# A change to a kernel

A Trainium2 kernel in raw Bass. Each change is traced through the code before it is run; then its result is given, and at the end why.

## The inputs

From the reference program:

~~~python
D_MODEL = 1024
BATCH = 1
SEQ = 256
DEPTH = 1
GRID_W = 64
CTX_LEN = 256
N_MIXERS = 2
MIXER_DELTA = 0
MIXER_HYENA = 1
N_DELTA_LAYERS = (DEPTH - MIXER_DELTA + N_MIXERS - 1) // N_MIXERS
N_HYENA_LAYERS = (DEPTH - MIXER_HYENA + N_MIXERS - 1) // N_MIXERS
EPS = 1e-6
DN_HEAD_DIM = 128
DN_HEADS = D_MODEL // DN_HEAD_DIM
DN_INNER = DN_HEADS * DN_HEAD_DIM
DN_CONV = 5
DN_CHUNK = 64
DN_CHUNK_LOG2 = 6
DN_PROJ = 4 * DN_INNER + 4 * DN_HEADS
HY_WIDTH = D_MODEL
HY_SHORT = 3
HY_BANDS = 16
HY_EMB = 1 + 2 * HY_BANDS
HY_FF = 64
HY_FAST = 0.3
HY_SLOW = 1.5
HY_TARGET = 1e-2
PEER_HEADS = 8
PEER_NKEYS = 128
PEER_EXPERTS = PEER_NKEYS * PEER_NKEYS
PEER_DK = 256
PEER_TOPK = 16
PEER_BLOCK = 128
DEPTH_2 = 2
D_MIX = D_MODEL
SSD_WIDTH = D_MIX // 2
SSD_HEAD_DIM = 64
SSD_HEADS = SSD_WIDTH // SSD_HEAD_DIM
SSD_GROUPS = 2
SSD_STATE = 64
SSD_CONV = 4
SSD_CONV_DIM = SSD_WIDTH + 2 * SSD_GROUPS * SSD_STATE
SSD_CHUNK = 128
DT_MIN = 0.001
DT_MAX = 0.1
HGRN_WIDTH = D_MIX // 4
def setup_inputs(seed=0):
    out = dict(first_inputs(seed))
    for name, value in second_inputs(seed + 1).items():
        if name != "x":
            out[name + "_2"] = value
    return out
def setup_inputs(seed=0):
    import zlib
    import numpy as np
    out = dict(_drawn_inputs(seed))
    spreads = {}
    factors = {'norm_g': 3.61,
     'dn_norm_g': 5.266,
     'norm_mix_g_2': 3.36,
     'norm_ffn_g_2': 3.298,
     'final_norm_g_2': 2.896,
     'conv_b_2': 6.155,
     'ssd_d_2': 2.807,
     'ssd_norm_g_2': 5.566,
     'hgrn_lower_bounds_2': 6.656,
     'hgrn_norm_g_2': 8.0,
     'b_grp_2': 6.705,
     'b_exp_2': 5.292}
    for name, (base, spread) in spreads.items():
        noise = np.random.default_rng([zlib.crc32(name.encode()), seed]).standard_normal(out[name].shape)
        drawn = base * np.exp(spread * noise) if base else spread * noise
        out[name] = jnp.asarray(drawn.astype(out[name].dtype))
    for name, factor in factors.items():
        out[name] = (out[name] * factor).astype(out[name].dtype)
    return out
~~~

## The kernel

This version passes the check below. Parts that the changes do not touch are left out, as marked.

~~~python
from contextlib import ExitStack
import numpy as np
import concourse.bass as bass
from concourse import mybir
F32 = mybir.dt.float32
U32 = mybir.dt.uint32
F32R = mybir.dt.float32r
ALU = mybir.AluOpType
ACT = mybir.ActivationFunctionType
AX = mybir.AxisListType.X
P = 128
T = 256
NT = T // P
D = 1024
KC = D // P
EPS = 1e-6
CW = 512
SLOT = KC * CW
# ... lines 19 to 24 left out
PH, NK, TOPK = 8, 128, 16
LAYERS = 2
SSD_H, HG_H, RE_H, HD = 8, 4, 4, 64
TAPS2 = 4
GATE_FLOOR = 1e-30
NGRP, EPG, NEXP, FE = 4, 8, 32, 256
# ... lines 31 to 33 left out
def shape_constants():
# ... lines 35 to 48 left out
    for lev in range(LEVELS):
        half, size = 1 << lev, 2 << lev
# ... lines 51 to 61 left out
    half = HD // 2
# ... lines 63 to 77 left out
    out, at = [], {}
    n = 0
    for k, v in parts.items():
        at[k] = (n, v.shape[1])
# ... lines 82 to 85 left out
class Steps:
    def __init__(self, sem, names, base=0, done=None):
        self.sem, self.names, self.at = sem, names, {n: base + i + 1 for i, n in enumerate(names)}
        assert len(self.at) == len(names)
        self.n, self.base, self.done = 0, base, done if done is not None else [base]
    def mark(self, ins, name):
        assert self.names[self.n] == name, (self.n, self.names[self.n], name)
        assert self.done[0] == self.base + self.n
        self.done[0] += 1
        self.n += 1
        ins.then_inc(self.sem, 1)
    def wait(self, eng, name):
        eng.wait_ge(self.sem, self.at[name])
# ... lines 99 to 110 left out
def build(nc, io):
    ctx = ExitStack()
    with ctx:
# ... lines 114 to 119 left out
        ring = sb("ring", [P, WORDS])
# ... lines 121 to 132 left out
        ident, ones, iota = cst[:, 0:P], cst[:, P:2 * P], cst[:, 2 * P:3 * P]
        X_at = taken[0]
        X = fixed(NT * D).rearrange("p (t d) -> p t d", t=NT)
        hT_at = taken[0]
        hT = fixed(KC * T).rearrange("p (k t) -> p k t", k=KC)
# ... lines 138 to 142 left out
        PS = ctx.enter_context(nc.psum_tensor("PS", [P, 8, 512], F32))
        def arena(off, *shape):
            n = int(np.prod(shape))
            v = ring[:, RB + off:RB + off + n]
            if len(shape) == 1:
                return v
            names = "abcd"[:len(shape)]
            return v.rearrange(f"p ({' '.join(names)}) -> p {' '.join(names)}",
                               **{names[i]: shape[i] for i in range(1, len(shape))})
        MOD = arena(26624, 6, D)
# ... lines 153 to 158 left out
        def steps(who, names):
            st = Steps(s_steps[who], names, n_steps[who], steps_done[who])
# ... lines 161 to 182 left out
        def ring_loads(src, count):
            first = len(free_at)
# ... lines 185 to 196 left out
        GRP = 4
# ... lines 198 to 208 left out
        def mod_chunk(bank, chunk, k, cond):
            for j in range(GRP):
                ins = nc.tensor.matmul(PS[32 * j:32 * j + 32, bank, :], cond, chunk[:, j, :], start=k == 0, stop=False,
                                       tile_position=(0, 32 * j))
            return ins
        def mod_bias(bank, bias):
            for j in range(GRP):
                ins = nc.tensor.matmul(PS[32 * j:32 * j + 32, bank, :], ones[0:1, 0:32], bias[:, j, :], start=False, stop=True,
                                       tile_position=(0, 32 * j))
# ... lines 218 to 237 left out
        def ada_stage():
# ... lines 239 to 244 left out
            cols, A = arena(5128, 2, 2, KC), arena(5160, 2, KC)
# ... lines 246 to 259 left out
            def pool(e, c):
                e.dma_start(X, io["x"].rearrange("o (t p) d -> p (o t) d", p=P)).then_inc(s_x, 16)
# ... lines 262 to 292 left out
            def dve(e, c):
# ... lines 294 to 305 left out
                pe_s.wait(e, "cols")
                dv_s.mark(nc.vector.tensor_copy(cols.rearrange("p w v k -> p k v w"),
                                                PS[:, 2, 0:4 * KC].rearrange("p (k v w) -> p k v w", k=KC, v=2)), "cols")
                dv_s.wait(e, "cols")
                ac_s.wait(e, ("ev", 2 * NT - 1, 1))
                dv_s.wait(e, ("ev", 2 * NT - 1, 0))
                dv_s.mark(nc.vector.scalar_tensor_tensor(A, cols[:, :, 1, :], 1.0, bc(gcol, 1, 2), ALU.add, ALU.mult), "A")
# ... lines 313 to 318 left out
            def pe(e, c):
# ... lines 320 to 341 left out
                strips = ident.rearrange("p (v h w x) -> p v h w x", v=2, h=2, w=2)
# ... lines 343 to 354 left out
        def out_norm_stage(tag, rows, rT, first, gain, tmp, pool, mods, sc, sh, dest, A, sq, HN, split=None, logits=None, early=None):
# ... lines 356 to 366 left out
            def cols(s):
# ... lines 368 to 370 left out
            def pe(e, c):
# ... lines 372 to 376 left out
                def product(t, s):
                    ring_wait(e, first + s)
# ... lines 379 to 408 left out
            def act(e, c):
# ... lines 410 to 422 left out
                def second_half(t):
                    squares(t, 1)
                    ac_s.wait(e, ("half", t))
                    ac_s.mark(A_.activation(sm[:, 8 + t:9 + t], sm[:, 2 * t + 1:2 * t + 2], ACT.Sqrt, bias=sm[:, 4 + t:5 + t],
                                            scale=1.0 / D), ("rt", t))
                def out(t):
                    pe_s.wait(e, ("hT", t, 1))
# ... lines 430 to 437 left out
                ac_s.wait(e, ("half", 0))
# ... lines 439 to 447 left out
            def dve(e, c):
# ... lines 449 to 462 left out
                def out(t):
                    pe_s.wait(e, ("hT", t, 0))
# ... lines 465 to 489 left out
        gate = arena(24576, NT, D)
# ... lines 491 to 661 left out
        V, K = ([(w, t, b) for b in range(2) for t in range(NQ)] for w in "vk")
# ... lines 663 to 738 left out
        def dve_dn2(e, c):
# ... lines 740 to 776 left out
            dn2_pe.wait(e, "G")
            c(D_.tensor_copy(Gc, tr_bank("G")[:, 0:64].rearrange("p (t c) -> p t c", t=NQ)))
            c(D_.tensor_copy(Gtot, tr_bank("G")[:, 64:128].rearrange("p (t c) -> p t c", t=NQ)))
# ... lines 780 to 786 left out
        def pe_dn2(e, c):
# ... lines 788 to 805 left out
            def sums(g):
                if g:
                    dn2_ac.wait(e, ("rt", g - 1))
                for j in range(4):
                    i = 4 * g + j
                    dn2_ac.wait(e, ("sq", i))
                    dn2_pe.mark(nc.tensor.matmul(PS[32 * j:32 * j + 32, 0, :], ones[:, 0:32], sq[:, j, :], start=True, stop=True,
                                                 tile_position=(0, 32 * j)), ("ss", i))
# ... lines 814 to 855 left out
                    nc.tensor.matmul(tr_bank("G")[:, o:o + 8], MASK[m], g16[:, t, d * 8:d * 8 + 8], start=True, stop=True)
                ins = nc.tensor.matmul(tr_bank("G")[:, 64 + t * 16:80 + t * 16], ones, g16[:, t, :], start=True, stop=True)
# ... lines 858 to 873 left out
        HB = DN_BLOCK
# ... lines 875 to 882 left out
        for spans in (((2 * DN_H * P, RB - 2 * DN_H * P),), ((RB, 8192), (RB + 26624, 2 * D))):
            take = carve(*spans)
            B = {n: take(P) for n in ("DT", "Araw", "kb", "vb", "kd", "qg0", "qg1", "qa0", "qa1", "tf", "wT", "vn")}
# ... lines 886 to 903 left out
        def cols(d, gi):
# ... lines 905 to 956 left out
        def half(u):
            return slice(HB * u, HB * u + HB)
        def up(d):
            return 1 - d
        def dl_pe_prog(e, c):
            T_ = nc.tensor
            def mm(o, a, b_, start=True, stop=True):
                return T_.matmul(o, a, b_, start=start, stop=stop)
            def blocks(o, a, b_, h):
                for u in range(2):
                    ins = T_.matmul(o[half(u), h, :], a[half(u), h, :], b_[half(u), h, :], start=True, stop=True,
                                    tile_position=(HB * u, HB * u))
# ... lines 969 to 1019 left out
            def operands(d, r):
                B = buf[d]
# ... lines 1022 to 1054 left out
            def inverse(gi):
                for d in range(2):
                    B, i, j = buf[d], up(d), d
# ... lines 1058 to 1066 left out
                for d in range(2):
                    B, j = buf[d], d
# ... lines 1069 to 1074 left out
            def recurrence(gi):
# ... lines 1076 to 1086 left out
                for d in range(2):
                    dl_ac[d].wait(e, (gi, "vn"))
                    if with_x(gi):
                        B = buf[d]
# ... lines 1091 to 1196 left out
        def dl_dve_prog(e, c):
# ... lines 1198 to 1263 left out
            def update(gi):
# ... lines 1265 to 1267 left out
                    dl_dv[d].mark(V.tensor_tensor(s, s, per_head(egl, d, gi), ALU.mult), (gi, "sg"))
                for d in range(2):
                    s = state[:, d, heads(gi), :]
                    dl_pe[d].wait(e, (gi, "ds"))
                    dl_dv[d].wait(e, (gi, "sg"))
# ... lines 1273 to 1365 left out
        def pool_delta(e, c):
            blank = ring[:, spare_at + 5 * P:spare_at + 5 * P + CW]
            c(nc.gpsimd.memset(blank, 0.0))
            for home in y_homes:
                e.dma_start(home.rearrange("(p a) (b d) -> p (a b) d", p=P, d=CW),
                            blank.unsqueeze(1).broadcast_to([P, 4 * D // CW, CW])).then_inc(s_blank, 16)
# ... lines 1372 to 1416 left out
        S = arena(6144, NT, NPH, NK)
# ... lines 1418 to 1464 left out
        def row_out(e, g):
            e.dma_start(mod_row[8 + GRP * g:8 + GRP * g + GRP, :],
                        ring[0:P:32, spare_at + g % 2 * CW:spare_at + (g % 2 + 1) * CW]).then_inc(s_lrow[g % 2], 16)
# ... lines 1468 to 1471 left out
        def pe_pq(e, c):
            def scores(names):
                e.wait_ge(s_pk, 16)
                for x in names:
# ... lines 1476 to 1480 left out
                    at = 0
# ... lines 1482 to 1534 left out
        def dve_pq(e, c):
# ... lines 1536 to 1563 left out
            def ranks(h0):
# ... lines 1565 to 1579 left out
            def pick(h0):
                hs = slice(h0, h0 + HH)
                picked = partf[:, :, :, hs, :].rearrange("p a t h k -> p (a t) (h k)")
                at = [(three[:, a, t], U1h[:, t, hs, a, :]) for a in range(2) for t in range(NT)]
# ... lines 1584 to 1625 left out
        G = arena(0, NK, T)
        GQ = 4
# ... lines 1628 to 1640 left out
        def load_w(sp):
            for m in range(NG0 * KC):
# ... lines 1643 to 1646 left out
                if k == 2:
                    first = 8 + GRP * (NG0 + g)
                    sp.dma_start(w_bias.rearrange("p n c -> p (n c)"),
                                 io["mod_b"][first:first + GRP].rearrange("n c -> (n c)").unsqueeze(0)).then_inc(s_wb, 16)
# ... lines 1651 to 1653 left out
        def dve_g(e, c):
            def equal(n):
                if n >= NHOT:
                    e.wait_ge(s_gmm, n - NHOT + 1)
                nc.vector.tensor_tensor(hot[:, n % NHOT], iota.unsqueeze(1).unsqueeze(1).broadcast_to([P, 2, GQ, P]),
                                        bc(idx[:, 0:2, n * GQ:n * GQ + GQ], 3, P), ALU.is_equal).then_inc(s_equal, 1)
            def scale(n):
                at, t = act_rows(n), n * GQ
                row = hot[:, n % NHOT, 1, at:GQ, :]
                e.wait_ge(s_equal, n + 1)
                nc.vector.tensor_tensor(row, row, bc(idx[:, 2, t + at:t + GQ], 2, P), ALU.mult).then_inc(s_scaled, 1)
# ... lines 1665 to 1670 left out
            nc.vector.tensor_tensor(xs_lo, hT, xs_hi32, ALU.subtract).then_inc(s_xlo, 1)
# ... lines 1672 to 1694 left out
        def act_g(e, c):
# ... lines 1696 to 1703 left out
            for n in range(NGR):
# ... lines 1705 to 1713 left out
                if n == NGR // 2:
                    e.wait_ge(s_px, 16)
                    nc.scalar.copy(xs_hi, hT).then_inc(s_xhi, 1)
# ... lines 1717 to 1723 left out
        def pool_g(e, c):
            e.dma_start(x_home, X.rearrange("p t d -> p (t d)")).then_inc(s_px, 16)
# ... lines 1726 to 1777 left out
        def pool_x(e, c):
            e.wait_ge(s_use, NPART - 2)
            e.dma_start(X.rearrange("p t d -> p (t d)"), x_home).then_inc(s_px, 16)
# ... lines 1781 to 1834 left out
        def pe_x(e, c):
# ... lines 1836 to 1846 left out
            def y(m, n, s, mm, start=False, stop=False):
# ... lines 1848 to 1850 left out
                for t in range(NT):
                    for h in range(2):
                        cols, tk = slice(h * CW, (h + 1) * CW), slice(t * P, (t + 1) * P)
# ... lines 1854 to 1865 left out
        def tail_stage(tag, gain, off, final=None, mix=None, gb_mix=None, store=None, loaded=()):
# ... lines 1867 to 1878 left out
            def cols(s):
# ... lines 1880 to 1882 left out
            def act(e, c):
# ... lines 1884 to 1889 left out
                def first_half(t):
# ... lines 1891 to 1893 left out
                    ac_s.wait(e, ("half", t))
# ... lines 1895 to 1907 left out
                def out(t):
                    if mix is not None:
                        pe_s.wait(e, ("hT", t, 1))
# ... lines 1911 to 1920 left out
            def dve(e, c):
# ... lines 1922 to 1945 left out
                def mix_norm(t):
                    ac_s.wait(e, ("rt2" if two else "rt", t))
                    at = 12 + t if two else 8 + t
# ... lines 1949 to 1951 left out
                def out(t):
                    pe_s.wait(e, ("hT", t, 0))
# ... lines 1954 to 2015 left out
            else:
                s_out = sem("s_store")
                def sp_store(sp):
                    for t in range(NT):
                        dv_s.wait(sp, ("n", t))
                        sp.dma_start(store[t], X[:, t, :]).then_inc(s_out, 16)
# ... lines 2022 to 2030 left out
        s_raw, raw_sum = [sem(f"e_raw{q}") for q in range(16)], [0] * 16
# ... lines 2032 to 2036 left out
        for layer in range(LAYERS):
            L = f"l{layer}_"
# ... lines 2039 to 2080 left out
            def proj(L=L, layer=layer, first_in=first_in):
# ... lines 2082 to 2201 left out
                def act(e, c):
                    A = nc.scalar
                    for u in range(NU):
                        if u < 4:
                            A.copy(xhi[:, 2 * u:2 * u + 2, :], hT[:, 2 * u:2 * u + 2, :]).then_inc(s_xhi, 1)
# ... lines 2207 to 2313 left out
            def mixers(L=L):
# ... lines 2315 to 2333 left out
                def compact(m):
                    for ch in range(NT):
                        for hp in range(2):
                            for j in range(4):
                                cols = slice(32 * j, 32 * j + 32)
                                for r in range(2):
# ... lines 2340 to 2346 left out
                                    at = ((2 * ch + hp) * nlev + lev) * 32
                                    ins = nc.tensor.matmul(PS[cols, bank + r, at:at + 32], a, b, start=True, stop=True,
                                                           tile_position=(HD * r, 32 * j))
                    return ins
                oT = arena(21940, KC, T)
                def values(seg, val, bank, heads):
                    for h in heads:
                        cols, r = slice(h * HD, (h + 1) * HD), HD * (h % 2)
# ... lines 2355 to 2363 left out
                def pe(e, c):
# ... lines 2365 to 2413 left out
                    for ch in range(NT):
                        for hp in range(2):
                            for r in range(2):
                                rows, at = slice(r * HD, r * HD + HD), (2 * ch + hp) * P
                                x6, x5 = EX[rows, 2 * hp + ch, 6, :], EX[rows, 2 * hp + ch, 5, :]
                                nc.tensor.matmul(PS[0:64, 4 + r, at + 64:at + P], x6[:, 0:64], x6[:, 64:P], start=True, stop=True,
                                                 tile_position=(HD * r, 0))
                                for b in (0, 64):
                                    ins = nc.tensor.matmul(PS[b:b + 32, 4 + r, at + b + 32:at + b + 64], x5[:, b:b + 32],
                                                           x5[:, b + 32:b + 64], start=True, stop=True,
                                                           tile_position=(HD * r, b))
# ... lines 2425 to 2443 left out
                    ac_s.wait(e, "place")
# ... lines 2445 to 2519 left out
                def dve(e, c):
# ... lines 2521 to 2531 left out
                    for lev in range(LEVELS):
                        if lev in (0, 4):
                            ac_s.wait(e, ("ex", lev // 4, 3))
                        half, size = 1 << lev, 2 << lev
# ... lines 2536 to 2581 left out
                    for t in range(NT):
                        pe_s.wait(e, ("st", t))
# ... lines 2584 to 2622 left out
            def router_logits(e, t, s_rt=s_rt, wrt=wrt):
                e.wait_ge(s_rt, 48)
                for k in range(KC):
                    ins = nc.tensor.matmul(PS[:, 0, t * 36:(t + 1) * 36], hT[:, k, t * P:(t + 1) * P], wrt[:, k, :],
# ... lines 2627 to 2629 left out
            out_pe = out_norm_stage(L + "out", MIX, arena(18868, KC, T), first_wo2, MOD[:, 2, :], arena(21940, CW),
                                    pool=load_router, mods=2 + 2 * layer, sc=MOD[:, 4, :], sh=MOD[:, 3, :], dest=hT,
                                    A=arena(23552, D), sq=arena(25600, D), HN=arena(26624, NT, D),
                                    logits=router_logits, early=early)
            NXR, NRAW, CHW = 3, 16, SLOT // 2
# ... lines 2635 to 2643 left out
                     one[3], quad[3]]
            def block_of(ranks):
                r = ranks[0]
                return (4 * min(r, NTWO) + 2 * min(r, NONE) + min(r, NPAIR) + r) // 4
            blocks, final_block = [], {}
            for ranks in items:
                n = 2 if ranks[0] < NTWO else 1
                blocks += [(block_of(ranks) + j, ranks, j == 0) for j in range(n)]
                final_block[ranks] = len(blocks) - 1
            NBLK = len(blocks)
            chunks = [("st", kind, None) for kind in "ABD"] + [(r, kind, ranks) for ranks in items for kind in "ABD" for r in ranks]
# ... lines 2655 to 2661 stand in the diff
            xr_all = arena(20480, NXR * D)
            xr = [xr_all[:, q * D:(q + 1) * D] for q in range(NXR)]
            xT = [arena(23552 + q * D, KC, P) for q in range(2)]
            yb = [arena(25600, D), arena(29696, D)]
            sg, hmid = [arena(28672 + q * FE, FE) for q in range(2)], [arena(29184 + q * FE, FE) for q in range(2)]
            hTs = [arena(26624 + q * FE, 2, P) for q in range(2)]
            hTb = [arena(30720 + q * FE, 2, P) for q in range(2)]
            HN = arena(26624, NT, D)
            ybl = arena(0, NT, 2, D)
            s_xrow = sem(L + "x_rows")
            s_xg, s_sc = [sem(L + f"x_gather{q}") for q in range(NXR)], [sem(L + f"y_scatter{q}") for q in range(2)]
            s_yl = [sem(L + f"y_load{t}") for t in range(NT)]
            x_rows = nc.dram_tensor(L + "x_rows_home", (T, D), F32).ap()
            y_rows = y_homes[layer]
            mo_pe = Steps(sem(L + "moe_pe"), ["lg", ("sA", 0), "rank", ("sB", 0), ("sA", 1), ("sB", 1), "table", ("sH", 0), ("sD", 0),
# ... lines 2677 to 2683 stand in the diff
            mo_dv = Steps(sem(L + "moe_dve"), ["x0", "x1", "M", ("ord", 0), ("ord", 1), "hot", ("ord", 2), ("ord", 3), "slot",
# ... lines 2685 to 2691 stand in the diff
                if len(shape) == 1:
                    return v
                names = "abcd"[:len(shape)]
                return v.rearrange(f"p ({' '.join(names)}) -> p {' '.join(names)}",
                                   **{names[i]: shape[i] for i in range(1, len(shape))})
            NA = 2 * NT
            brt, before = spare(288, 36), spare(324, P)
            lgt, own, mine = spare(452, NT, 36), spare(524, NT, 2, NEXP), spare(652, NT, NEXP)
            r1, r2, rr = spare(716, NT, 4, 8), spare(780, NT, 8), spare(796, 200)
            rank, total = spare(996, NT, NEXP), spare(1060, NT, NEXP)
            key, left, best = spare(1124, NEXP), spare(1156, NEXP), spare(1188, NEXP)
            order = spare(1220, NEXP).bitcast(U32)
            values, lost = spare(1252, NA, 3), spare(1264, 2 * NBLK)
# ... lines 2705 to 2722 stand in the diff
            def load_experts(sp, layer=layer, mo_pe=mo_pe, mo_dv=mo_dv, order=order, chunks=chunks, NRAW=NRAW, load_chunk=load_chunk,
                             final_block=final_block, y_rows=y_rows, ybl=ybl, s_sc=s_sc, s_yl=s_yl, NBLK=NBLK):
                at = {}
                for n, (r, kind, ranks) in enumerate(chunks):
                    if r == "st":
                        continue
                    if n >= NRAW:
                        was, what, of = chunks[n - NRAW]
                        if was == "st":
                            mo_pe.wait(sp, ("s" + what, 1))
                        else:
                            mo_pe.wait(sp, ({"A": "GA", "B": "G", "D": "D"}[what], final_block[of]))
                    if r not in at:
                        mo_dv.wait(sp, ("ord", r // 8))
                        at[r] = sp.value_load(order[0:1, r:r + 1], min_val=0, max_val=NEXP - 1)
# ... lines 2738 to 2744 stand in the diff
                row = io[f"ng_mix{layer + 1}"] if layer + 1 < LAYERS else io["final2"]
                sp.dma_start(GT, row.unsqueeze(0).broadcast_to([P, D])).then_inc(s_next[layer], 16)
                if layer + 1 < LAYERS:
                    load_mod_now(sp, layer + 1, 0)
            release_ring(L + "mixers")
            stream.append(load_static)
            stream.append(lambda sp, out_pe=out_pe: out_pe.wait(sp, ("mm", 1, 1)))
# ... lines 2752 to 2760 stand in the diff
                def act(e, c):
                    A = nc.scalar
                    def x_half(i):
                        mo_pe.wait(e, ("X", i))
                        mo_ac.mark(A.copy(xT[i % 2][:, 0:4, :], PS[:, 4, :].rearrange("p (k s) -> p k s", k=4)), ("xa", i))
                    mo_dv.wait(e, "x0")
                    mo_ac.mark(A.activation(rr[:, 8:16], rr[:, 8:16], ACT.Exp), "e0")
                    mo_dv.wait(e, "x1")
                    mo_ac.mark(A.activation(rr[:, 66:68], rr[:, 66:68], ACT.Exp), "e1")
                    for q in range(NXR):
                        ins = A.copy(xr[q], HN[:, 0, :])
                    mo_ac.mark(ins, "fill")
                    for t in range(NT):
                        mo_pe.wait(e, ("sB", t))
                        mo_ac.mark(A.activation(sg[t], PS[:, 4 + t, 0:FE], ACT.Silu), ("ssilu", t))
                    e.wait_ge(s_xrow, 16)
                    for t in range(NT):
                        mo_pe.wait(e, ("sH", t))
                        mo_ac.mark(A.copy(hTs[t], PS[:, 6, t * FE:t * FE + FE].rearrange("p (f s) -> p f s", f=2)), ("shh", t))
                    x_half(0)
                    x_half(1)
                    for i in range(NBLK):
                        mo_pe.wait(e, ("G", i))
                        mo_ac.mark(A.activation(sg[i % 2], PS[:, i % 2, 0:FE], ACT.Silu), ("silu", i))
                        if i + 2 < NBLK:
                            x_half(i + 2)
                        mo_pe.wait(e, ("H", i))
                        mo_ac.mark(A.copy(hTb[i % 2], PS[:, 6, i % 2 * FE:i % 2 * FE + FE].rearrange("p (f s) -> p f s", f=2)),
                                   ("hh", i))
                    return mo_ac
                def dve(e, c):
# ... lines 2792 to 2797 stand in the diff
                    def y_rows_out(i):
                        mo_pe.wait(e, ("D", i))
                        if i >= 2:
                            e.wait_ge(s_sc[i % 2], 16 * (i // 2))
                        mo_dv.mark(V.tensor_tensor(yb[i % 2], PS[:, 2:4, :].rearrange("p n d -> p (n d)"), MOD[:, 5, :], ALU.mult),
                                   ("y", i))
                    pcol = small_sums[:, 0:1]
                    kown, rown, pown, low, mid, su, sb_u, sb_f, sa_f = (small_sums[:, 4 + 4 * n:8 + 4 * n] for n in range(9))
                    su, sb_u = su.bitcast(U32), sb_u.bitcast(U32)
                    mask3, mask7, width = (small_sums[:, 52 + 4 * n:56 + 4 * n] for n in range(3))
                    width = width.bitcast(U32)
                    gate2, odds, least, product2 = small_sums[:, 40:42], small_sums[:, 42:44], small_sums[:, 44:46], small_sums[:, 48:52]
                    tok, row, weight = (values[:, :, f].rearrange("p (t j) -> p t j", t=NT) for f in (1, 0, 2))
                    scratch = rr[:, 0:P]
                    c(V.tensor_tensor(scratch, ident, iota, ALU.mult))
                    V.tensor_scalar(rev, iota[:, 0:NEXP], -1.0, float(NEXP - 1), ALU.mult, ALU.add)
# ... lines 2814 to 2816 left out
                    c(V.scalar_tensor_tensor(tok, bc(iota[:, 0:2], 2, 2), float(P), pcol.unsqueeze(2).broadcast_to([P, 2, 2]),
                                             ALU.mult, ALU.add))
                    c(V.scalar_tensor_tensor(row, bc(iota[:, 0:2], 1, 2), float(T), tok, ALU.mult, ALU.add))
                    e.wait_ge(s_rt, 48)
                    mo_pe.wait(e, "lg")
# ... lines 2822 to 2824 left out
                    mo_dv.mark(V.tensor_tensor(v(8, 8), grp, bc(rr[:, 0:2], 2, NGRP), ALU.subtract), "x0")
                    c(V.tensor_tensor(v(16, 8), grp, bc(rr[:, 0:2], 2, NGRP), ALU.is_equal))
                    c(V.scalar_tensor_tensor(v(16, 8), v(16, 8), -1000.0, bc(iota[:, 0:NGRP], 1, NT), ALU.mult, ALU.add))
                    c(V.tensor_reduce(rr[:, 2:4], v(16, 8), AX, ALU.min))
                    c(V.tensor_tensor(v(16, 8), v(16, 8), bc(rr[:, 2:4], 2, NGRP), ALU.is_equal))
# ... lines 2830 to 2839 left out
                    mo_dv.mark(V.tensor_tensor(rr[:, 66:68], v(24, 16)[:, :, 1], v(24, 16)[:, :, 0], ALU.subtract), "x1")
                    two = rr[:, 90:122].rearrange("p (t j x) -> p t j x", t=NT, j=2)
                    c(V.tensor_tensor(two, iota[:, 0:EPG].unsqueeze(1).unsqueeze(1).broadcast_to([P, NT, 2, EPG]),
                                      bc(v(70, 16)[:, :, 0:2], 3, EPG), ALU.is_equal))
# ... lines 2844 to 2849 left out
                    mo_ac.wait(e, "e0")
                    c(V.tensor_reduce(rr[:, 4:6], v(8, 8), AX, ALU.add))
                    mo_ac.wait(e, "e1")
# ... lines 2853 to 2858 left out
                    mo_pe.wait(e, "rank")
# ... lines 2860 to 2862 left out
                    c(V.scalar_tensor_tensor(key, key, float(NEXP), rev, ALU.mult, ALU.add))
                    def ranked(n):
# ... lines 2865 to 2869 left out
                        mo_dv.mark(V.max_index(order[:, 8 * n:8 * n + 8], m, s), ("ord", n))
# ... lines 2871 to 2880 left out
                    V.tensor_scalar(mid, pown, float(NONE), 2.0, ALU.min, ALU.mult)
                    c(V.scalar_tensor_tensor(low, pown, float(NPAIR), pown, ALU.min, ALU.add))
                    c(V.tensor_tensor(low, low, mid, ALU.add))
                    c(V.tensor_scalar(mid, pown, float(NTWO), 4.0, ALU.min, ALU.mult))
                    c(V.tensor_tensor(low, low, mid, ALU.add))
                    V.tensor_scalar(su, rown, 9.0, None, ALU.mult)
                    V.tensor_scalar(mask3, pown, float(NTWO), -128.0, ALU.is_ge, ALU.mult)
                    c(V.tensor_scalar(mask7, pown, float(NONE), -64.0, ALU.is_ge, ALU.mult))
                    V.tensor_scalar(mid, pown, float(NPAIR), -32.0, ALU.is_ge, ALU.mult)
# ... lines 2890 to 2896 left out
                    c(V.tensor_copy(sb_f, sb_u))
                    mo_ac.wait(e, "fill")
                    e.wait_ge(s_xrow, 16)
                    V.tensor_tensor(hot_block, bc(iota[:, 0:NBLK], 1, NA), bc(sb_f, 2, NBLK), ALU.is_equal)
                    c(V.scalar_tensor_tensor(sa_f, sb_f, -float(P), low, ALU.mult, ALU.add))
                    V.tensor_tensor(hot_slot, bc(iota, 1, NA), bc(sa_f, 2, P), ALU.is_equal)
                    mo_dv.mark(V.tensor_tensor(hot_values, bc(hot_block, 2, 3), bc(values, 3, NBLK), ALU.mult), "hot")
                    ranked(2)
                    ranked(3)
                    c(V.tensor_tensor(product2, own[:, :, :, STAT].rearrange("p t j -> p (t j)"), values[:, :, 2], ALU.mult))
# ... lines 2907 to 2918 stand in the diff
                            x_half(0)
                        mo_pe.wait(e, ("sD", t))
                        mo_dv.mark(V.tensor_tensor(yb[t], PS[:, 2 * t:2 * t + 2, :].rearrange("p n d -> p (n d)"), MOD[:, 5, :], ALU.mult),
# ... lines 2922 to 2945 stand in the diff
                    def landed(r, kind):
                        n = chunk_no[r, kind]
                        q = (n + FIRST_RAW) % NRAW
                        e.wait_ge(s_raw[q], chunk_at[n])
                        return raws[q]
# ... lines 2951 to 2972 stand in the diff
                        return ins
                    def gate_up(i, kind):
                        b, ranks, first = blocks[i]
                        if kind == "A":
                            mo_ac.wait(e, ("xa", i))
                            mo_dv.wait(e, ("xd", i))
                            mo_dv.wait(e, ("sy", 0) if i < 2 else ("h", i - 2))
                        mo_pe.mark(gate_up_part(kind, ranks, i % 2, xT[i % 2]), ("GA" if kind == "A" else "G", i))
                    def turn(i):
                        if i:
                            mo_ac.wait(e, ("xa", i - 1))
                            mo_dv.wait(e, ("xd", i - 1))
                        e.wait_ge(s_xg[i % NXR], 16 * (i // NXR + 1))
                        v = xr[i % NXR].rearrange("p (c k) -> p k c", k=KC)
                        for k in range(KC):
                            ins = T_.transpose(PS[:, 4 + k // 4, k % 4 * P:(k % 4 + 1) * P], v[:, k, :], ident)
                        mo_pe.mark(ins, ("X", i))
                    def down(i):
                        b, ranks, first = blocks[i]
                        mo_ac.wait(e, ("hh", i))
                        mo_dv.wait(e, ("y", i - 1) if i else ("sy", 1))
                        mo_pe.mark(down_part(ranks, 2, hTb[i % 2]), ("D", i))
# ... lines 2995 to 3007 stand in the diff
                    for a in range(NA):
                        ins = T_.matmul(PS[:, 7, 0:3 * NBLK], hot_slot[:, a, :], hot_values[:, a].rearrange("p f b -> p (f b)"),
                                        start=a == 0, stop=a == NA - 1)
                    mo_pe.mark(ins, "table")
                    mo_dv.wait(e, ("sh", 0))
                    mo_pe.mark(flip_hidden(0), ("sH", 0))
                    mo_ac.wait(e, ("shh", 0))
                    mo_pe.mark(down_part(("st",), 0, hTs[0]), ("sD", 0))
                    mo_dv.wait(e, ("sh", 1))
                    mo_pe.mark(flip_hidden(1), ("sH", 1))
                    turn(0)
                    mo_ac.wait(e, ("shh", 1))
                    mo_pe.mark(down_part(("st",), 2, hTs[1]), ("sD", 1))
                    turn(1)
                    for i in range(NBLK):
                        if i == NBLK - 1:
                            down(i - 1)
                        gate_up(i, "A")
                        if 0 < i < NBLK - 1:
                            down(i - 1)
# ... lines 3028 to 3041 stand in the diff
                    def column(b, f):
                        return bass.IndirectOffsetOnAxis(ap=where[:, f * NBLK + b:f * NBLK + b + 1], axis=0)
                    def gather(i):
                        if i >= NXR:
                            mo_pe.wait(e, ("X", i - NXR))
                        e.indirect_dma_start(out=xr[i % NXR], out_offset=None, in_=x_rows, in_offset=column(blocks[i][0], 1),
                                             bounds_check=T - 1, oob_is_err=False).then_inc(s_xg[i % NXR], 16)
                    def scatter(i):
                        mo_dv.wait(e, ("y", i))
                        e.indirect_dma_start(out=y_rows, out_offset=column(blocks[i][0], 0), in_=yb[i % 2], in_offset=None,
                                             bounds_check=2 * T - 1, oob_is_err=False).then_inc(s_sc[i % 2], 16)
                    e.dma_start(x_rows.rearrange("(t p) d -> p t d", p=P), HN).then_inc(s_xrow, 16)
                    e.wait_ge(s_xrow, 16)
                    mo_ac.wait(e, "fill")
# ... lines 3056 to 3068 stand in the diff
            if layer == LAYERS - 1:
                tail_stage(L + "moe_out", None, 20480, final=GT, loaded=((s_next[1], 16),),
                           store=io["out"].rearrange("o (t p) d -> t p (o d)", p=P))
        block = ctx.enter_context(nc.Block())
        pool_last = max(k for k, (name, progs) in enumerate(stages) if "pool" in progs)
        def all_at(k):
            return 4 * min(k + 1, pool_last + 1) + 3 * max(k - pool_last, 0)
        def run(eng, kind, chain):
            for k, (name, progs) in enumerate(stages):
                if kind in progs:
                    steps = progs[kind](eng, chain)
                    if steps is not None:
                        assert steps.n == len(steps.names), (name, kind, steps.n)
                        eng.wait_ge(steps.sem, steps.base + steps.n)
                eng.sem_inc(s_bar, 1)
                if kind == "pool" and k == pool_last:
# ... lines 3085 to 3102 left out
def slots(w):
    n = w.shape[1] // CW
    return np.ascontiguousarray(w.reshape(P, KC, n, CW).transpose(2, 0, 1, 3)).reshape(n, P, SLOT)
def layout(i):
# ... lines 3107 to 3111 left out
    a["mod_b"] = np.concatenate([i["ada_b"][0][4 * CW:]] + [i["b_ada_2"][l] for l in range(LAYERS)]).reshape(-1, CW)
# ... lines 3113 to 3161 left out
~~~

## The check

Each version is built for the chip and then run in the instruction-level simulator with its race detector on. The run must end, and the outputs must be finite and agree with the reference within bounds. A version can fail by a data race, a semaphore race, a deadlock, NaN or inf, wrong values, a read of memory that it has not written, or a refusal by the build. The simulator fills memory that was never written with NaN and refuses most reads of bytes that still belong to an earlier tile.

## Change 1, to the kernel above

~~~diff
--- before.py
+++ after.py
@@ -2655,7 +2655,7 @@
             chunk_no = {(r, kind): n for n, (r, kind, ranks) in enumerate(chunks)}
             chunk_at, FIRST_RAW = [], 6
             for n, (r, kind, ranks) in enumerate(chunks):
-                raw_sum[(n + FIRST_RAW) % NRAW] += 16 if kind == "D" else 32
+                raw_sum[(n + FIRST_RAW) % NRAW] += 16
                 chunk_at.append(raw_sum[(n + FIRST_RAW) % NRAW])
             assert NBLK == 18 and sorted(b for b, ranks, first in blocks) == list(range(NBLK))
             raws = [ring[:, q * CHW:(q + 1) * CHW] for q in range(NRAW)]
@@ -2677,7 +2677,7 @@
                                               ("sH", 1), ("X", 0), ("sD", 1), ("X", 1)] +
                           [x for i in range(NBLK) for x in
                            (([("D", i - 1)] if i == NBLK - 1 else []) + [("GA", i)] + ([("D", i - 1)] if 0 < i < NBLK - 1 else []) +
-                            [("G", i)] + ([("X", i + 2)] if i + 2 < NBLK else []) + [("H", i)])] + [("D", NBLK - 1), "last"])
+                            [("G", i)] + ([("X", i + 2)] if i + 2 < NBLK else []) + [("H", i)])] + [("D", NBLK - 1, 0), ("D", NBLK - 1, 1), "last"])
             mo_ac = Steps(sem(L + "moe_act"), ["e0", "e1", "fill", ("ssilu", 0), ("ssilu", 1), ("shh", 0), ("shh", 1), ("xa", 0), ("xa", 1)] +
                           [x for i in range(NBLK) for x in
                            ([("silu", i)] + ([("xa", i + 2)] if i + 2 < NBLK else []) + [("hh", i)])])
@@ -2685,7 +2685,7 @@
                                                ("sh", 0), ("sh", 1), ("sy", 0), ("xd", 0), ("sy", 1), ("xd", 1)] +
                           [x for i in range(NBLK) for x in
                            (([("y", i - 1)] if i else []) + [("h", i)] + ([("xd", i + 2)] if i + 2 < NBLK else []))] +
-                          [("y", NBLK - 1)])
+                          [("y", NBLK - 1, 0), ("y", NBLK - 1, 1)])
             def spare(off, *shape):
                 n = int(np.prod(shape))
                 v = ring[:, spare_at + off:spare_at + off + n]
@@ -2705,18 +2705,16 @@
             where, weight_of = spare(1300, 2 * NBLK).bitcast(U32), spare(1336, NBLK)
             ws, rev = spare(1354, NT), spare(1356, NEXP)
             small_sums = spare(1388, 80)
-            last_token = spare(1468, NT)
-            last_place = arena(31232, NT, P)
+            last_token = [spare(1468, NT), small_sums[:, 64:64 + NT]]
+            last_place = [arena(31232, NT, P), arena(27136, NT, P)]
             hot_slot, hot_block = yb[0][:, 0:NA * P].rearrange("p (a s) -> p a s", a=NA), yb[1][:, 0:NA * NBLK].rearrange("p (a b) -> p a b", a=NA)
             hot_values = yb[1][:, 128:128 + NA * 3 * NBLK].rearrange("p (a f b) -> p a f b", a=NA, f=3)
             def load_chunk(sp, n, gate, up, down, raws=raws, chunks=chunks, NRAW=NRAW, FIRST_RAW=FIRST_RAW):
                 q, kind = (n + FIRST_RAW) % NRAW, chunks[n][1]
                 if kind == "D":
-                    sp.dma_start(raws[q].rearrange("p (k n) -> p k n", k=2), down.rearrange("(k p) n -> p k n", p=P)).then_inc(s_raw[q], 16)
+                    sp.dma_start(raws[q], down.rearrange("(p k) n -> p (k n)", k=2)).then_inc(s_raw[q], 16)
                 else:
-                    half = slice(0, CHW // 2) if kind == "A" else slice(CHW // 2, CHW)
-                    for g, w in enumerate((gate, up)):
-                        sp.dma_start(raws[q][:, g * CHW // 2:(g + 1) * CHW // 2], w[:, half]).then_inc(s_raw[q], 16)
+                    sp.dma_start(raws[q], gate if kind == "A" else up).then_inc(s_raw[q], 16)
             def load_static(sp, layer=layer, load_chunk=load_chunk, STAT=STAT):
                 for n in range(3):
                     load_chunk(sp, n, *(io[f"w_{what}{layer}"][STAT] for what in ("gate", "up", "down")))
@@ -2738,7 +2736,7 @@
                     load_chunk(sp, n, *(io[f"w_{what}{layer}"][bass.ds(at[r], 1)].rearrange("o a b -> (o a) b")
                                         for what in ("gate", "up", "down")))
                 for q in range(2):
-                    sp.wait_ge(s_sc[q], 16 * ((NBLK - q) // 2))
+                    sp.wait_ge(s_sc[q], 16 * ((NBLK - 1 - q) // 2))
                 back = y_rows.rearrange("(j t p) d -> p t j d", j=2, t=NT)
                 for t in range(NT):
                     sp.dma_start(ybl[:, t], back[:, t]).then_inc(s_yl[t], 16)
@@ -2752,9 +2750,9 @@
             def static_early(e, chunk_no=chunk_no, chunk_at=chunk_at, raws=raws):
                 q = (chunk_no["st", "A"] + FIRST_RAW) % NRAW
                 e.wait_ge(s_raw[q], chunk_at[chunk_no["st", "A"]])
-                w = raws[q].rearrange("p (g k f) -> p g k f", g=2, k=4)
-                for k in range(2):
-                    nc.tensor.matmul(PS[:, 4, :].rearrange("p (g f) -> p g f", g=2), hT[:, k, 0:P], w[:, :, k, :], start=k == 0, stop=False)
+                w = raws[q].rearrange("p (k f) -> p k f", k=KC)
+                for k in range(4):
+                    nc.tensor.matmul(PS[:, 4, 0:FE], hT[:, k, 0:P], w[:, k, :], start=k == 0, stop=False)
             early.append(static_early)
             def experts(L=L, mo_pe=mo_pe, mo_ac=mo_ac, mo_dv=mo_dv, router_logits=router_logits, s_rt=s_rt, chunk_at=chunk_at,
                         s_xrow=s_xrow, s_xg=s_xg, s_sc=s_sc, s_yl=s_yl, x_rows=x_rows, y_rows=y_rows):
@@ -2792,6 +2790,10 @@
                     V = nc.vector
                     def v(lo, n):
                         return rr[:, lo:lo + n].rearrange("p (t k) -> p t k", t=NT)
+                    def paired(a):
+                        return a.rearrange("p (j f) -> p j f", f=2)
+                    def apart(a):
+                        return a.rearrange("p (f j) -> p j f", f=2)
                     def x_half(i):
                         mo_pe.wait(e, ("X", i))
                         mo_dv.mark(V.tensor_copy(xT[i % 2][:, 4:8, :], PS[:, 5, :].rearrange("p (k s) -> p k s", k=4)), ("xd", i))
@@ -2907,12 +2909,13 @@
                     c(V.tensor_reduce(ws, product2.rearrange("p (t j) -> p t j", t=NT), AX, ALU.add))
                     mo_pe.wait(e, "table")
                     V.tensor_copy(weight_of, PS[:, 7, 2 * NBLK:3 * NBLK])
-                    V.tensor_scalar_add(last_token[:, 0:1], PS[:, 7, NBLK + blocks[-1][0]:NBLK + blocks[-1][0] + 1], -1.0)
+                    for q, (b, ranks, first) in enumerate((blocks[-1], blocks[-2])):
+                        V.tensor_scalar_add(last_token[q][:, 0:1], PS[:, 7, NBLK + b:NBLK + b + 1], -1.0)
                     c(V.tensor_scalar(lost, PS[:, 7, 0:2 * NBLK], 0.0, NOWHERE, ALU.is_equal, ALU.mult))
                     mo_dv.mark(V.scalar_tensor_tensor(where, PS[:, 7, 0:2 * NBLK], -1.0, lost, ALU.add, ALU.add), "slot")
                     for t in range(NT):
                         mo_ac.wait(e, ("ssilu", t))
-                        mo_dv.mark(V.scalar_tensor_tensor(hmid[t], PS[:, 4 + t, FE:2 * FE], ws[:, t:t + 1], sg[t], ALU.mult, ALU.mult),
+                        mo_dv.mark(V.scalar_tensor_tensor(apart(hmid[t]), paired(PS[:, 4 + t, FE:2 * FE]), ws[:, t:t + 1], paired(sg[t]), ALU.mult, ALU.mult),
                                    ("sh", t))
                     for t in range(NT):
                         if t:
@@ -2922,24 +2925,33 @@
                                    ("sy", t))
                         mo_dv.wait(e, ("sy", t))
                         c(V.tensor_tensor(X[:, t, :], X[:, t, :], yb[t], ALU.add))
-                    c(V.tensor_scalar_add(last_token[:, 1:2], last_token[:, 0:1], -float(P)))
-                    for t in range(NT):
-                        ins = V.tensor_scalar(last_place[:, t, :], iota, last_token[:, t:t + 1], None, ALU.is_equal)
+                    V.tensor_scalar_add(last_token[0][:, 1:2], last_token[0][:, 0:1], -float(P))
+                    c(V.tensor_scalar_add(last_token[1][:, 1:2], last_token[1][:, 0:1], -float(P)))
+                    for q in range(2):
+                        for t in range(NT):
+                            ins = V.tensor_scalar(last_place[q][:, t, :], iota, last_token[q][:, t:t + 1], None, ALU.is_equal)
                     c(ins)
                     x_half(1)
                     for i, (b, ranks, first) in enumerate(blocks):
                         if i:
                             y_rows_out(i - 1)
                         mo_ac.wait(e, ("silu", i))
-                        mo_dv.mark(V.scalar_tensor_tensor(hmid[i % 2], PS[:, i % 2, FE:2 * FE], weight_of[:, b:b + 1], sg[i % 2],
-                                                          ALU.mult, ALU.mult), ("h", i))
+                        mo_dv.mark(V.scalar_tensor_tensor(apart(hmid[i % 2]), paired(PS[:, i % 2, FE:2 * FE]), weight_of[:, b:b + 1],
+                                                          paired(sg[i % 2]), ALU.mult, ALU.mult), ("h", i))
                         if i + 2 < NBLK:
                             x_half(i + 2)
-                    y_rows_out(NBLK - 1)
-                    for t in range(NT):
+                    def add_rows(t):
                         e.wait_ge(s_yl[t], 16)
                         for j in range(2):
                             c(V.tensor_tensor(X[:, t, :], X[:, t, :], ybl[:, t, j, :], ALU.add))
+                    add_rows(0)
+                    i = NBLK - 1
+                    e.wait_ge(s_sc[i % 2], 16 * (i // 2))
+                    for s in range(2):
+                        mo_pe.wait(e, ("D", i, s))
+                        mo_dv.mark(V.tensor_tensor(yb[i % 2][:, s * CW:(s + 1) * CW], PS[:, 2 + s, :], MOD[:, 5, s * CW:(s + 1) * CW],
+                                                   ALU.mult), ("y", i, s))
+                    add_rows(1)
                     return mo_dv
                 def pe(e, c):
                     T_ = nc.tensor
@@ -2951,22 +2963,24 @@
                     def strips(ranks):
                         w = P // len(ranks)
                         return [(r, slice(q * w, q * w + w), (0, q * w) if q or w < P else None) for q, r in enumerate(ranks)]
-                    def gate_up_part(kind, ranks, bank, x, ks=range(4)):
-                        w = {r: landed(r, kind).rearrange("p (g k f) -> p g k f", g=2, k=4) for r in ranks}
-                        for j in ks:
-                            k = j + 4 * (kind == "B")
+                    def gate_up_part(kind, ranks, bank, x, ks=range(KC)):
+                        w = {r: landed(r, kind).rearrange("p (k f) -> p k f", k=KC) for r in ranks}
+                        half = slice(0, FE) if kind == "A" else slice(FE, 2 * FE)
+                        for k in ks:
                             for r, cols, at in strips(ranks):
-                                ins = T_.matmul(PS[cols, bank, :].rearrange("p (g f) -> p g f", g=2), x[:, k, cols],
-                                                w[r][:, :, j, :], start=k == 0, stop=k == KC - 1, tile_position=at)
+                                ins = T_.matmul(PS[cols, bank, half], x[:, k, cols], w[r][:, k, :], start=k == 0, stop=k == KC - 1,
+                                                tile_position=at)
                         return ins
-                    def down_part(ranks, bank, h):
+                    def down_part(ranks, bank, h, order=((0, 0), (0, 1), (1, 0), (1, 1))):
                         w = {r: landed(r, "D").rearrange("p (f n) -> p f n", f=2) for r in ranks}
-                        for f in range(2):
-                            for n2 in range(2):
-                                for r, cols, at in strips(ranks):
-                                    ins = T_.matmul(PS[cols, bank + n2, :], h[:, f, cols], w[r][:, f, n2 * CW:(n2 + 1) * CW],
-                                                    start=f == 0, stop=f == 1, tile_position=at)
+                        for f, n2 in order:
+                            for r, cols, at in strips(ranks):
+                                ins = T_.matmul(PS[cols, bank + n2, :], h[:, f, cols], w[r][:, f, n2 * CW:(n2 + 1) * CW],
+                                                start=f == 0, stop=f == 1, tile_position=at)
                         return ins
+                    def place(q, t, s):
+                        return T_.matmul(PS[:, 4 + 2 * t + s, :], last_place[q][:, t, :],
+                                         yb[(NBLK - 1 - q) % 2][:, s * CW:(s + 1) * CW], start=q == 1, stop=q == 0)
                     def flip_hidden(t):
                         for f in range(2):
                             ins = T_.transpose(PS[:, 6, t * FE + f * P:t * FE + (f + 1) * P], hmid[t][:, f * P:(f + 1) * P], ident)
@@ -2995,13 +3009,13 @@
                     def static_part(kind, t):
                         mo_pe.mark(gate_up_part(kind, ("st",), 4 + t, hT[:, :, t * P:(t + 1) * P]), ("s" + kind, t))
                     mo_pe.mark(router_logits(e, 1), "lg")
-                    mo_pe.mark(gate_up_part("A", ("st",), 4, hT[:, :, 0:P], (2, 3)), ("sA", 0))
-                    gate_up_part("B", ("st",), 4, hT[:, :, 0:P], (0,))
+                    mo_pe.mark(gate_up_part("A", ("st",), 4, hT[:, :, 0:P], range(4, KC)), ("sA", 0))
+                    gate_up_part("B", ("st",), 4, hT[:, :, 0:P], (0, 1))
                     mo_dv.wait(e, "M")
                     T_.matmul(PS[:, 1, 0:2 * NEXP], before, mine.rearrange("p t x -> p (t x)"), start=True, stop=True)
                     mo_pe.mark(T_.matmul(PS[:, 1, 2 * NEXP:4 * NEXP], ones, mine.rearrange("p t x -> p (t x)"), start=True, stop=True),
                                "rank")
-                    mo_pe.mark(gate_up_part("B", ("st",), 4, hT[:, :, 0:P], (1, 2, 3)), ("sB", 0))
+                    mo_pe.mark(gate_up_part("B", ("st",), 4, hT[:, :, 0:P], range(2, KC)), ("sB", 0))
                     static_part("A", 1)
                     static_part("B", 1)
                     mo_dv.wait(e, "hot")
@@ -3028,14 +3042,23 @@
                         gate_up(i, "B")
                         if i + 2 < NBLK:
                             turn(i + 2)
+                        if i == NBLK - 1:
+                            mo_ac.wait(e, ("xa", i))
+                            mo_dv.wait(e, ("y", i - 1))
+                            place(1, 0, 0)
+                            place(1, 0, 1)
                         mo_dv.wait(e, ("h", i))
                         mo_pe.mark(flip_hidden(i % 2), ("H", i))
-                    down(NBLK - 1)
-                    mo_dv.wait(e, ("y", NBLK - 1))
-                    for t in range(NT):
-                        for s in range(2):
-                            ins = T_.matmul(PS[:, 4 + 2 * t + s, :], last_place[:, t, :], yb[(NBLK - 1) % 2][:, s * CW:(s + 1) * CW],
-                                            start=True, stop=True)
+                    i = NBLK - 1
+                    place(1, 1, 1)
+                    mo_ac.wait(e, ("hh", i))
+                    for s in range(2):
+                        mo_pe.mark(down_part(blocks[i][1], 2, hTb[i % 2], ((0, s), (1, s))), ("D", i, s))
+                    place(1, 1, 0)
+                    for s in range(2):
+                        mo_dv.wait(e, ("y", i, s))
+                        for t in range(NT):
+                            ins = place(0, t, s)
                     mo_pe.mark(ins, "last")
                     return mo_pe
                 def pool(e, c):
@@ -3056,13 +3079,13 @@
                     mo_dv.wait(e, "slot")
                     for i in range(NXR):
                         gather(i)
-                    for i in range(NBLK + 1):
+                    for i in range(NBLK):
                         if i + NXR < NBLK:
                             gather(i + NXR)
                         if i >= 2:
                             scatter(i - 2)
                     for q in range(2):
-                        e.wait_ge(s_sc[q], 16 * ((NBLK - q) // 2))
+                        e.wait_ge(s_sc[q], 16 * ((NBLK - 1 - q) // 2))
                 stage(L + "experts", pe=pe, act=act, dve=dve, pool=pool)
             stream.append(load_experts)
             experts()
~~~

### Trace

1. The diff, hunk by hunk.
- `raw_sum` adds 16 per chunk: `s_raw`, `chunk_at`.
- `mo_pe` and `mo_dv` names: the last D and y are split in two.
- `last_token` and `last_place` become pairs, at `small_sums[:, 64:66]` and `arena(27136, NT, P)`.
- `load_chunk`: one DMA per chunk; A is gate, B is up, D has interleaved rows.
- SP waits for 8 scatters on each `s_sc`.
- `static_early`: k = 0..3 into bank 4, columns 0:FE.
- `paired`/`apart` views for `hmid`.
- DVE: two placements, `add_rows`, y in halves.
- PE: `gate_up_part`, `down_part`, `place` in banks 4 to 7.
- Static ranges; end of the PE loop; pool loop `range(NBLK)`.

2. Chunk semaphores. Each chunk now has one DMA with `.then_inc(s_raw[q], 16)`, and `raw_sum` grows by 16. Waits and increments agree. A raw is [P, 2048]. The old code sliced `w[:, half]` from 2048 columns, so a whole gate or up fills a raw as (k f) with k=8, matching `landed(r, kind).rearrange("p (k f) -> p k f", k=KC)`.

3. Does the hidden order match the down rows? `"(p k) n -> p (k n)"` puts row 2p+k on partition p. `apart(hmid)` at f*128+j receives `paired` element 2j+f. `flip_hidden` moves block f, column j to partition j. `h[:, f]` on partition j is hidden 2j+f, equal to the weight row. The views both have shape [128, 128, 2]. Closed.

4. Does the up group destroy the gate group in the same bank? `start=k == 0` for B clears the bank's written bits after A has issued k=7. Per the Trainium skill's PSUM page only bits are cleared, and TensorE writes land in issue order, so the complete gate data stays. For token half 0, early issues k 0..3, then `range(4, KC)`, then B k 0,1, then `range(2, KC)`: each k once, only A's and B's first clearing. `static_early` now reads `hT` k=2,3 too; its place in `out_norm_stage` is left out, so its order with the `hT` copies cannot be read.

5. Names. `load_experts` waits for `("D", final_block[of])`; could this ask for the vanished `("D", 17)`? The last item `quad[3]` has 12 chunks, and the wait refers to n-16, so it never reaches that item. `down(i)` runs to 16 and asks for y 15. The PE order for i=17 is D16, GA17, G17, H17, D17 halves, last, as listed. DVE marks y16, h17, then the halves. The counts fit.

6. Scatter counts. Pool trips i=2..17 scatter blocks 0..15: eight per queue. SP waits for 16*(17//2)=128 and 16*(16//2)=128. `y16` waits `s_sc[0]` ≥ 128 (blocks 0..14), and y17 waits `s_sc[1]` ≥ 128 (1..15). No wait lacks its increments. `add_rows(0)` waits for `s_yl[0]`, which needs only y up to 15, already marked, so there is no cycle.

7. Does the earlier `ybl` load overwrite live weights? `ybl = arena(0, NT, 2, D)` has 4096 words at RB. The value of RB is left out; if `FIRST_RAW = 6` marks the raw at arena 0, these are raws 6 and 7. With NTWO=3, NONE=7 (the mask names) and NPAIR=15, four ones, pairs and quads give 18 blocks and 31 ranks, so 96 chunks. Raws 6 and 7 last hold n=80 and 81. The order ends `one[3], quad[3]`: n=81 is the A chunk of block 16, n=80 the D chunk of an earlier item. y15 follows D15, which PE issues after GA16. Both are finished. Closed under that reading of the left-out constants.

8. Final PSUM. `place(1, 0, s)` writes banks 4 and 5 after `("xa", 17)` and y16, which follows xd17 on DVE. `place(1, 1, 1)` writes bank 7, whose table was read long before. `place(1, 1, 0)` writes bank 6 after `("hh", 17)`. `place(0, t, s)` adds with start false onto the same bank. DVE reads bank 2 while PE fills bank 3: different banks. Block 16 is in `yb[0]`, block 17 in `yb[1]`. The values add up, and empty slots carry token -1, matching no column.

9. `last_token[1]` takes `small_sums` 64:66. The printed users stop at 64 (`52 + 4*n` to 64). Some lines there are left out; no printed overlap.

10. `last_place[1]` covers arena 27136 to 27392. Earlier owners: `HN` (26624 to 28672), read by the `x_rows` DMA and the fill copies; DVE waited for `"fill"` and `s_xrow` before "hot", so the write is safe. `hTs` ends at 27136. Who writes there next? `MOD = arena(26624, 6, D)`, so `MOD[:, 0, :]` is 26624 to 27648 and contains all of `last_place[1]`.

11. Which MOD write can happen while it is live? In layer 0 SP ends `load_experts` with `load_mod_now(sp, layer + 1, 0)`. Its body is left out. By addresses, row 2 (28672) holds `sg` and `hmid`, row 3 holds `yb[1]`, row 4 holds `hTb` and `last_place[0]`, and row 5 is the gain of every y. Only rows 0 and 1 are free for a prefetch there, which fits the argument 0 and the next layer's shift and scale. Nothing printed after the `s_sc` waits holds SP back; if the function waits inside, that is unseen.

12. Ordering of the two. SP passes once scatters 14 and 15 have landed, that is after y15. PE reads `last_place[1]` in `place(1, 0, 0)` after y16 and in `place(1, 1, 0)` after D17. No printed wait on SP names y16, D17 or "last". The DMA write of MOD row 0 and these reads are therefore unordered. In the old code only `hTs` lay at the start of row 0, dead after `("sD", 1)`, and 27136 upwards was unused by then. `last_place[0]` at 31232 lies in row 4, which this prefetch cannot safely include.

13. The `GT` load is also issued earlier, after y15 rather than y16; GT's address is left out, so nothing follows from it.

14. Weighing: layout, counts, step names, PSUM groups and raw reuse close. The fault met first is the layer-0 prefetch of MOD row 0 over `last_place[1]`, unordered with the placement matmuls. It depends on the unseen body of `load_mod_now`, but the occupied rows leave little else for it to write. The race detector is expected to report a data race in SBUF.

Verdict before the run: it fails with a data race (chance of passing: 35 in 100).

### Result

The version failed with a data race.

~~~text
RaceCondition: Single-core race (core 0)
WRITE(ring) without proper synchronization with prior op READ(ring) which is PE instruction #9881, but this WRITE is only synchronized with PE instructions through #9801. The current op is SDMA packets on HWDGE queue of SP (qSPDynamicHW) engines 0,1,2,3,4,5,6,7,8,9,10,11,12,13,14,15 (#463 on engine 0).
Prior Instruction I-15292 :  PE Matmult out=[dt.float32@PS_set+2560:[[4096, 128], [1, 512]]] in=[dt.float32@ring_set+38400:[[53120, 128], [1, 512]], dt.float32@ring_set+39424:[[53120, 128], [1, 128]]] start_tensor_calc=True stop_tensor_calc=False tile_size=(128, 128) tile_position=(0, 0) 
Current Instruction I-998 :  SP DMACopy out=[dt.float32@ring_set+38912:[[53120, 128], [1, 2048]]] in=[dt.float32@mod_row_set+10240:[[0, 128], [1, 2048]]] queue=qSPDynamicHW mode=Copy oob_is_err=True cce_op=AluOpType.bypass single_packet=False ant_dge_precooked=True  update:S[mod_l2]+=16
~~~

## Trying a fix

Steps 10 to 12 found it: 38400 is `yb[0]` plus 512, 39424 `last_place[1]`, PS 2560 bank 5, hence `place(1, 0, 1)`; SP writes MOD rows 0 and 1, 38912 to 40960. Arena 31488 to 31744, behind `last_place[0]` in row 4, is free in print, so no wait is needed.

~~~diff
--- before.py
+++ after.py
@@ -2707,5 +2707,5 @@
             small_sums = spare(1388, 80)
             last_token = [spare(1468, NT), small_sums[:, 64:64 + NT]]
-            last_place = [arena(31232, NT, P), arena(27136, NT, P)]
+            last_place = [arena(31232, NT, P), arena(31488, NT, P)]
             hot_slot, hot_block = yb[0][:, 0:NA * P].rearrange("p (a s) -> p a s", a=NA), yb[1][:, 0:NA * NBLK].rearrange("p (a b) -> p a b", a=NA)
             hot_values = yb[1][:, 128:128 + NA * 3 * NBLK].rearrange("p (a f b) -> p a f b", a=NA, f=3)
~~~

The SP write ends at arena 28672, well below 31488, and the moved tile ends at 31744, just before MOD row 5, the live gain. Row 4 already holds `hTb` and `last_place[0]` for the same stage. The risks are a left-out user of those 256 words, a left-out use of `small_sums` 64 to 66, and wrong values in layer 1 that the race hid. The printed counts and layouts agree, so a pass is likely. Chance of passing: 87 in 100.

The patched version passed the check.

The pass confirms that the prefetch and the placement reads no longer meet under this check; the patched version was not run on a chip. The patch cures the overlap by moving one tile, adds no order and gives up nothing of the change. The printed lines show no other user of arena 31488 to 31744 in this stage; the left-out lines were not read, so for them only the pass speaks. A wait of SP for `"last"` before `load_mod_now` would also do, but holds the prefetch back.

## Why change 1 failed

The rule: a DMA's write over operands that another engine still reads needs a semaphore order. By the Trainium skill's DMA page the DMA engines do not wait on semaphores, so the issuing sequencer must wait before it dispatches the DMA. Before the change the printed lines kept nothing of this stage live in rows 0 and 1 by then. A chip would be exposed too: the prefetch could replace the one-hot before PE reads it (not run).

The trace in hindsight. Steps 10 to 12 decided it: the MOD overlap, then "No printed wait on SP names y16, D17 or "last"". Step 11 inferred rows 0 and 1 from occupied addresses because `load_mod_now` is left out; the 2048-word write confirms that.

Step 13 holds: the old wait, 144 on queue 0 and 128 on queue 1, included the scatter of block 16. Restoring that wait together with the scatter of block 16 would not have closed the race: that scatter follows y16, and so do the placement reads, with no order between the scatter and PE's reads.

Step 7 guessed RB from `FIRST_RAW = 6`; the message's DMA start gives 38912 − 26624 = 12288 = 6 × 2048. Its NTWO, NONE and NPAIR values stay a guess that fits 18 blocks. The patched version's pass leaves no failure under this check from step 4's unread `hT` order or step 9's `small_sums` range.

To carry over. When a change adds a buffer, compare its address range and its last reader with every prefetch that may write while it is live. Where the ranges overlap, the issuing sequencer needs an order after the last reader, or the buffer needs another place.
